# A change to a kernel

A Trainium2 kernel in raw Bass. Each change is traced through the code before it is run; then its result is given, and at the end why.

## The inputs

From the reference program:

~~~python
D_MODEL = 1024
BATCH = 1
SEQ = 256
DEPTH = 1
HEAD_DIM = 64
BRANCH_WIDTH = D_MODEL // 2
N_BRANCHES = 4
N_HEADS = BRANCH_WIDTH // HEAD_DIM
SSM_HEADS = N_HEADS
SSM_GROUPS = 2
SSM_STATE = 128
SSM_CONV = 4
SSM_CHUNK = 256
SSM_BC = SSM_GROUPS * SSM_STATE
SSM_CONV_DIM = BRANCH_WIDTH + 2 * SSM_BC
MOBA_BLOCK = 256
MOBA_TOPK = 3
MOBA_Q_CHUNK = 64
FOX_Q_BLOCK = 128
SWA_WINDOW = 128
SWA_KV_HEADS = 2
REL_BUCKETS = 32
REL_MAX_EXACT = REL_BUCKETS // 2
REL_MAX_DISTANCE = 1024
N_BIAS_HEADS = 2 * N_HEADS
D_FF = 256 * math.ceil(8 * D_MODEL / 3 / 256)
NORM_EPS = 1e-6
SPLIT_SIZES = (
    BRANCH_WIDTH,
    SSM_CONV_DIM,
    SSM_HEADS,
    3 * BRANCH_WIDTH,
    3 * BRANCH_WIDTH,
    N_HEADS,
    BRANCH_WIDTH,
    2 * SWA_KV_HEADS * HEAD_DIM,
    N_BRANCHES * D_MODEL,
)
D_IN_PROJ = sum(SPLIT_SIZES)
SPLIT_POINTS = [int(v) for v in np.cumsum(SPLIT_SIZES)[:-1]]
CHUNK = 64
Q_BLOCK = 128
N_MIX_HEADS = D_MODEL // HEAD_DIM
RWKV_DECAY_LORA = 64
def setup_inputs(seed=0):
    out = dict(first_inputs(seed))
    for name, value in second_inputs(seed + 1).items():
        if name != "x":
            out[name + "_2"] = value
    return out
def setup_inputs(seed=0):
    import zlib
    import numpy as np
    out = dict(_drawn_inputs(seed))
    spreads = {}
    factors = {'conv_b': 3.3,
     'sinks': 2.795,
     'rwkv_w2_2': 6.622,
     'rwkv_a0_2': 4.159,
     'rwkv_k_k_2': 118.866,
     'rwkv_k_a_2': 3.15,
     'rwkv_gn_g_2': 15.496,
     'rwkv_gn_b_2': 39.949,
     'mla_q_norm_g_2': 8.0,
     'mla_kv_norm_g_2': 8.0,
     'mla_q_qk_g_2': 8.0,
     'mla_k_qk_g_2': 8.0,
     'gdn_o_norm_g_2': 13.124,
     'ln_ffn_g_2': 3.564,
     'rwkv_r_k_2': 4.069}
    for name, (base, spread) in spreads.items():
        noise = np.random.default_rng([zlib.crc32(name.encode()), seed]).standard_normal(out[name].shape)
        drawn = base * np.exp(spread * noise) if base else spread * noise
        out[name] = jnp.asarray(drawn.astype(out[name].dtype))
    for name, factor in factors.items():
        out[name] = (out[name] * factor).astype(out[name].dtype)
    return out
~~~

## The kernel

This version passes the check below. Parts that the changes do not touch are left out, as marked.

~~~python
from contextlib import ExitStack
import concourse.bass as bass
from concourse import mybir
F32 = mybir.dt.float32
F32R = mybir.dt.float32r
I32 = mybir.dt.int32
ALU = mybir.AluOpType
ACT = mybir.ActivationFunctionType
AX_X = mybir.AxisListType.X
P = 128
S = 256
TT = S // P
D = 1024
KD = D // P
HD = 64
NH = 8
# ... lines 17 to 23 left out
RH = 6
# ... lines 25 to 62 left out
CONSTS = [("ident", 128), ("causal", 256), ("ssd_mask", 384), ("mla_mask", 256), ("ones", 256)]
TABLES = [("onehot", 384), ("table_mask", 384)]
def columns(table):
    at, out = 0, {}
# ... lines 67 to 74 left out
UNITS = [(b, h) for b in (2, 0, 1, 3) for h in range(NH)]
# ... lines 76 to 104 left out
           6: [("beta", 0), ("beta", 1), ("g_e",), ("g_k",)]}
PLACES = sorted((matrix(c, h), c, h) for c in range(2) for h in range(RH))
def inverse_names(fam):
    out = [(fam, "t0", g) for g in range(3)]
    out += [("av", 0), ("av", 1)] if fam == "rw" else []
    for lv in range(1, LEVELS):
        out += GDN_PRE.get(lv, []) if fam == "rw" else []
        out += [(fam, "p", lv, g) for g in range(3)]
        if lv < LEVELS - 1:
            out += [(fam, "t", lv, g) for g in range(3)]
        out += [(fam, "tt", lv, g) for g in range(3)]
    return out
SOLVE_RW = [("sa", 0), ("st",), ("gv_T", 0), ("gv_T", 1), ("gk_T",), ("r1", 0), ("r1", 1), ("sa", 1), ("y", 0), ("y", 1)]
POST_RW = [("gn_mean", 0), ("gn_mean", 1), ("gn_var", 0), ("gn_var", 1)]
GDN_MATS = [("decay", g) for g in range(3)] + [("gkk", g) for g in range(4)] + [("gqk", g) for g in range(4)]
SOLVE_G = [("du", 0), ("gst",), ("gr1", 0), ("gr1", 1), ("du", 1), ("o", 0), ("o", 1), ("o_ss", 0), ("o_ss", 1)]
FILLS += ring(MATS + inverse_names("rw") + SOLVE_RW + POST_RW
              + GDN_MATS + inverse_names("gd") + SOLVE_G, ALL8)
FILLS += norm_fills(3) + [(("down2", b), 4 + b) for b in range(4)]
FILL_AT = {name: k for k, (name, _) in enumerate(FILLS)}
FILL_USES = []
_seen = [0] * 8
for _name, _b in FILLS:
    FILL_USES.append(_seen[_b])
    _seen[_b] += 1
def build(nc, x, weights, params, params2, consts, tables, rel_bias, norm_final, positions, table_dram, out):
    with ExitStack() as ctx:
        def sb(name, shape, dt=F32):
            return ctx.enter_context(nc.sbuf_tensor(name, shape, dt))
        sems = {}
        def sem(name):
            if name not in sems:
                sems[name] = ctx.enter_context(nc.semaphore(name))
            return sems[name]
        places = {}
        def placed(name, shape):
            places[name] = (nc.sbuf_base + 31) // 32 * 32
            return sb(name, shape)
        def over(name, place, at, shape):
            return nc.alloc_sbuf_tensor_at(name, [P] + shape, F32R, offset=places[place] + 4 * at)
        rings = [sb(f"weights{i}", [P, SLOT]) for i in range(NRING)]
        X = sb("X", [P, TT, D])
        HN = placed("HN", [P, TT, D])
        HT = placed("HT", [P, KD, S])
        PRM = sb("PRM", [P, NP1])
        CST = sb("CST", [P, NC])
        NF = sb("NF", [P, D])
        RELB = sb("RELB", [32, 2 * NH])
# ... lines 153 to 159 stand in the diff
        OVER_HT, OVER_HN = over("OVER_HT", "HT", 0, [KD, S]), over("OVER_HN", "HN", 0, [KD, S])
        FIRST_HIGH, FIRST_LOW = over("FIRST_HIGH", "BIAS", 0, [KD, S]), over("FIRST_LOW", "BIAS", KD * S, [KD, S])
        IN2_HIGH, IN2_LOW = over("IN2_HIGH", "ARENA", 11008, [KD, S]), over("IN2_LOW", "ARENA", 13056, [KD, S])
        W_HIGH = [[over(f"W_HIGH{b}{i}", "ARENA", at, [PIECE]) for i, at in enumerate(ats)]
                  for b, ats in enumerate(((10240, 14336), (0, 2048), (2816, 4864)))]
        W_LOW = [[over(f"W_LOW{b}{i}", "ARENA", at, [PIECE]) for i, at in enumerate(ats)]
                 for b, ats in enumerate(((12288, 24064), (4096, 6144), (6912, 8960)))]
        HID1_HIGH, HID1_LOW = over("HID1_HIGH", "ARENA", 0, [FF1_KT, S]), over("HID1_LOW", "ARENA", 16384, [FF1_KT, S])
        HID2_HIGH, HID2_LOW = over("HID2_HIGH", "ARENA", 8192, [FF2_KT, S]), over("HID2_LOW", "ARENA", 16384, [FF2_KT, S])
        def area(at, *shape):
            n = 1
            for v in shape:
                n *= v
            a = ARENA[:, at:at + n]
            if len(shape) == 2:
                a = a.rearrange("p (a b) -> p a b", a=shape[0])
            return a
        def prm(name, j=0, n=1):
            a = PCOL[name][0] + j
            return PRM[:, a:a + n]
        P2 = BIAS[:, :, :].rearrange("p a b -> p (a b)")
        def prm2(name, j=0, n=1):
            a = P2COL[name][0] + j
            return P2[:, a:a + n]
        def cst(name):
            a, b = CCOL[name]
            return CST[:, a:b]
        TBL = ARENA[:, 8192:8192 + NT]
        def tbl(name):
            a, b = TCOL[name]
            return TBL[:, a:b]
        ident = cst("ident")
        ones = cst("ones")
        GT = area(0, TT, 4 * D)
        SG = area(5632, 2, 512)
        HF1 = area(6656, 2, 512)
        XBC = area(8192, 8, S)
        CQ1, CK1 = area(10240, 4, S), area(11264, 4, S)
        BQ1, BK1 = area(12288, 4, S), area(13312, 4, S)
        DQ1, DK1 = area(14336, 4, S), area(15360, S)
        CV1, BV1, DV1 = area(15616, TT, BW), area(16640, TT, BW), area(17664, TT, P)
        YB = [HN[:, 0, :].rearrange("p (t w) -> p t w", t=TT)] + [area(17920 + 1024 * i, TT, BW) for i in range(3)]
        SILZ = HN[:, 1, :].rearrange("p (t w) -> p t w", t=TT)
        CB = area(20992, 2, 384)
        XDT = area(21760, TT, BW)
        SB_, PB_, PT_ = area(22784, 2, 384), area(23552, 2, 384), area(24320, 2, 384)
        YT_HIGH = [over(f"YT_HIGH{i}", "ARENA", at, [4, S]) for i, at in enumerate((8192, 9216))]
        YT_LOW = [over(f"YT_LOW{i}", "ARENA", at, [4, S]) for i, at in enumerate((16384, 22016))]
# ... lines 208 to 261 left out
        def piece_parts(k):
            kind = PIECES[k][0]
            rows = {"branch": 4, "down1": 2, "down2": 2}.get(kind, KD)
            b = 1 if kind in ("in1", "out2", "ffn2", "down2") else 2 if kind == "in2" else 0
            n = rows * piece_source(k).shape[-1]
            return [t[b][k % 2][:, 0:n].rearrange("p (k n) -> p k n", k=rows) for t in (W_HIGH, W_LOW)]
        def piece_source(k):
            kind, i, j = PIECES[k]
            width = CHUNKS[CHUNK_AT[kind, i]][2]
            rows = {"branch": 4, "down1": width // D, "down2": width // D}.get(kind, KD)
            w = rings[weight_slots(kind, i)[0]][:, 0:width].rearrange("p (k n) -> p k n", k=rows)
            if kind in ("down1", "down2"):
                return w[:, 2 * j:2 * j + 2, :]
            n = 512 if kind == "branch" else 256
            return w[:, :, j * n:min((j + 1) * n, width // rows)]
        def wait_piece_used(eng, k):
            kind, i, j = PIECES[k]
            if (kind, i) in TOKEN_CHUNKS and j == 0:
                eng.wait_ge(sem("first_halves"), TOKEN_CHUNKS.index((kind, i)) + 1)
            elif kind in ("ffn1", "ffn2", "in1", "in2"):
                eng.wait_ge(sem("jobs_written"), JOB_AT[kind, i, j] + 1)
            elif kind == "branch":
                eng.wait_ge(sem("jobs_written"), JOB_AT[kind, i, 2 * j + 1] + 1)
            elif kind in ("out1", "out2"):
                eng.wait_ge(sem("jobs_written"), JOB_AT[kind, i, 1] + 1)
            elif PIECES[k + 1:k + 2] and PIECES[k + 1][0] == kind:
                eng.wait_ge(sem(kind + "_pieces_read"), pieces_before(kind, i, j, (kind,)))
            else:
                eng.wait_ge(sem("fills_written"), FILL_AT[kind, 3] + 1)
        def attention_units(n):
            return sum(1 for b, _ in ALL_UNITS[:n] if b != 0)
        ALL_UNITS = UNITS + [(4, h) for h in range(MH)]
        NU = len(UNITS)
        block = ctx.enter_context(nc.Block())
        @block.sync
        def _(sp):
            for k, (kind, i, width) in enumerate(CHUNKS):
                if k >= NRING:
                    was, n = CHUNKS[k - NRING][0:2]
                    if (was, n, 0) in PIECE_AT:
                        sp.wait_ge(sem("pieces_split"), max(PIECE_AT[p] for p in PIECES if p[:2] == (was, n)) + 1)
                    else:
                        sp.wait_ge(sem("jobs_written"), max(JOB_AT[j] for j in JOBS if j[:2] == (was, n)) + 1)
                if k == 1:
                    sp.wait_ge(sem("consts_in"), 16 * 3)
                src = weights[OFFSET[k]:OFFSET[k + 1]].rearrange("(p n) -> p n", p=P)
                sp.dma_start(rings[k % NRING][:, 0:width], src).then_inc(sem(f"weights_in{k % NRING}"), 16)
            for b in range(4):
                wait_fill_out(sp, ("down2", b))
                tt, dc = divmod(b, 2)
                sp.dma_start(out[0, tt * P:(tt + 1) * P, dc * 512:(dc + 1) * 512],
                             X[:, tt, dc * 512:(dc + 1) * 512]).then_inc(sem("out_stored"), 16)
            sp.wait_ge(sem("out_stored"), 16 * 4)
        SUMSQ, MEANSQ, RMS, RSTD = [STAT[:, 2 * i:2 * i + 2] for i in range(4)]
        NEGM, RSUM, RREC, ESINK = [STAT[:, 8 + 4 * i:12 + 4 * i].rearrange("p (u t) -> p u t", u=2) for i in range(4)]
        DTT = STAT[:, 24:40]
        NSINK = STAT[:, 40:48]
        EGC = STAT[:, 48:51]
# ... lines 320 to 326 stand in the diff
        def _(pe):
            state = {"fill": 0, "job": 0, "operand": None}
            def wait_operand(k):
                if state["operand"] is not None:
                    if k % 2 == 0:
                        wait_fill_out(pe, (*state["operand"], k // 2))
                    if k == KD - 1:
                        state["operand"] = None
            def open_fill(name):
                f = state["fill"]
                assert FILLS[f][0] == name, (FILLS[f], name)
                b = FILLS[f][1]
                if FILL_USES[f]:
                    pe.wait_ge(sem(f"fill_out{b}"), FILL_USES[f])
                return BK[b]
            def close_fill(ins):
                state["fill"] += 1
                ins.then_inc(sem("fills_written"), 1)
            def open_job(job):
                j = state["job"]
                assert JOBS[j] == job, (JOBS[j], job)
                if j >= 4:
                    pe.wait_ge(sem(f"job_out{j % 4}"), j // 4)
                return BK[j % 4]
            def close_job(ins):
                state["job"] += 1
                ins.then_inc(sem("jobs_written"), 1)
            def chunk(kind, i, k, n):
                slot, turn = weight_slots(kind, i)
                pe.wait_ge(sem(f"weights_in{slot}"), 16 * turn)
                return rings[slot][:, 0:k * n].rearrange("p (k n) -> p k n", k=k)
            def product_f(o, w, a, n=P):
                for k in range(KD):
                    wait_operand(k)
                    ins = pe.matmul(o, w[:, k, a:a + n], HT[:, k, :], start=(k == 0), stop=(k == KD - 1))
                return ins
            def product_t(o, w, tt, a, n, ks=range(KD)):
                for k in ks:
                    ins = pe.matmul(o, HT[:, k, tt * P:(tt + 1) * P], w[:, k, a:a + n],
                                    start=(k == 0), stop=(k == KD - 1))
                return ins
            def norm_transposes(n):
                banks = []
                for b in range(4):
                    banks.append(open_fill(("norm", n, b)))
                    state["fill"] += 1
                for tt in range(TT):
                    pe.wait_ge(sem(f"hn{tt}_ready"), n + 1)
                    for b in range(4):
                        for j in range(2):
                            k = 2 * b + j
                            ins = pe.transpose(banks[b][:, j * S + tt * P:j * S + (tt + 1) * P],
                                               HN[:, tt, k * P:(k + 1) * P], ident)
# ... lines 380 to 412 left out
                for j in range(2):
                    w = split_piece(kind, i, j)
                    for tt in range(TT):
                        if j == 0:
                            o = open_job((kind, i, tt))
                            state["job"] += (1 if tt == 0 else 0)
                        if late and j == 0:
                            pe.wait_ge(sem("y2_split"), 1)
                            product3(o[:, 0:S], [[part[:, k, tt * P:(tt + 1) * P] for k in range(5)] for part in (high, low)],
                                     [[part[:, k, :] for k in range(5)] for part in w], last=False)
                    for tt in range(TT):
                        o = job_bank((kind, i, tt))
                        if late and j == 0:
                            for k in range(5, KD):
                                pe.wait_ge(sem("y2_split"), k - 3)
                                ins = product3(o[:, 0:S], [[part[:, k, tt * P:(tt + 1) * P]] for part in (high, low)],
                                               [[part[:, k, :]] for part in w], first=False, last=(k == KD - 1))
                        else:
                            ins = product3(o[:, j * S:(j + 1) * S],
                                           [[part[:, k, tt * P:(tt + 1) * P] for k in range(KD)] for part in (high, low)],
                                           [[part[:, k, :] for k in range(KD)] for part in w])
                        if j:
                            ins.then_inc(sem("jobs_written"), 1)
                        elif tt:
                            ins.then_inc(sem("first_halves"), 1)
                state["job"] += 1
            pe.wait_ge(sem("params_in"), 16 * 2)
            norm_transposes(0)
            pe.wait_ge(sem("consts_in"), 16 * 3)
            o = open_fill(("table",))
            close_fill(pe.matmul(o[0:2 * NH, 0:384], RELB[:, :], tbl("onehot")[0:32, :], start=True, stop=True))
            first = (FIRST_HIGH, FIRST_LOW)
            stream = [[part[:, k, :] for k in range(KD)] for part in first]
            w = split_piece("in1", 0, 0)
            o = open_job(("in1", 0, 0))
            product3(o[:, 0:S], [[part[:, k, 0:P] for k in range(KD)] for part in w], stream)
            for tt in range(TT):
                ins = product3(o[:, S + tt * P:S + (tt + 1) * P],
                               [[part[:, k, tt * P:(tt + 1) * P] for k in range(KD)] for part in first],
                               [[part[:, k, P:2 * P] for k in range(KD)] for part in w])
            close_job(ins)
            w = split_piece("in1", 0, 1)
            o = open_job(("in1", 0, 1))
            close_job(product3(o[:, 0:S], [[part[:, k, :] for k in range(KD)] for part in w], stream))
            for i in (1, 2, 3):
                f_jobs_split("in1", i, *first)
                if i == 2:
# ... lines 460 to 466 stand in the diff
            for tt in range(TT):
                o = open_fill(("xs_T", tt))
                for k in range(4):
                    ins = pe.transpose(o[:, k * P:(k + 1) * P], XBC[:, k, tt * P:(tt + 1) * P], ident)
                close_fill(ins)
            for g in range(2):
                o = open_fill(("cb", g))
                pe.matmul(o[:, 0:S], XBC[:, 4 + g, 0:P], XBC[:, 6 + g, :], start=True, stop=True)
                close_fill(pe.matmul(o[:, S:384], XBC[:, 4 + g, P:S], XBC[:, 6 + g, P:S], start=True, stop=True))
            for i in range(4, 11):
                (t_jobs_split if ("in1", i) in TOKEN_CHUNKS else f_jobs_split)("in1", i, *first)
# ... lines 478 to 493 stand in the diff
                pb, t = HD * (h % 2), h // 2
                if br == 4:
                    q, k = QTm[0:QK, h, :], KTm[0:QK, h, :]
                elif br == 3:
                    pb, t = HD * (h // 4), h % 4
                    q, k = DQ1[pb:pb + HD, t, :], DK1[pb:pb + HD, :]
                else:
                    Q, K = (CQ1, CK1) if br == 2 else (BQ1, BK1)
                    q, k = Q[pb:pb + HD, t, :], K[pb:pb + HD, t, :]
                for (c0, c1, q0) in ((0, P, 0), (P, 384, P)):
# ... lines 504 to 512 stand in the diff
                    return
                pe.wait_ge(sem("probs_ready"), u + 1)
                n = attention_units(u)
                if n:
                    pe.wait_ge(sem("probsT_by_act"), n)
                for j in range(3):
                    ins = pe.transpose(BK[6][:, j * P:(j + 1) * P], PB_[:, u % 2, j * P:(j + 1) * P], ident)
                ins.then_inc(sem("probsT_written"), 1)
            def values(u):
                br, h = ALL_UNITS[u]
                if br == 0:
                    pe.wait_ge(sem("mix_by_pool"), u + 1 - attention_units(u + 1))
                else:
                    pe.wait_ge(sem("probsT_by_act"), attention_units(u + 1))
                if u >= 1:
                    pe.wait_ge(sem("heads_done"), u)
                V, a = {0: (XDT, h * HD), 1: (BV1, h * HD), 2: (CV1, h * HD), 3: (DV1, (h // 4) * HD),
                        4: (VM, h * HD)}[br]
                o = BK[7][:, (u % 2) * P:(u % 2 + 1) * P]
                pt = PT_[:, u % 2, :]
                pe.matmul(o[:, 0:HD], pt[:, 0:P], V[:, 0, a:a + HD], start=True, stop=True)
                pe.matmul(o[:, HD:2 * HD], pt[:, P:2 * P], V[:, 0, a:a + HD], start=True, stop=False)
                pe.matmul(o[:, HD:2 * HD], pt[:, 2 * P:3 * P], V[:, 1, a:a + HD], start=False, stop=True)\
                    .then_inc(sem("heads_written"), 1)
            for i in range(5, 11):
                wait_job_out(pe, ("in1", i, 0))
                wait_job_out(pe, ("in1", i, 1))
            for name in (("xs_T", 0), ("xs_T", 1), ("cb", 0), ("cb", 1)):
                wait_fill_out(pe, name)
            pe.wait_ge(sem("rows_ready"), 1)
            pe.wait_ge(sem("stream_by_pool"), 1)
            for u in range(NU + 1):
                if u < NU:
                    scores(u)
                if u >= 1:
                    probs_T(u - 1)
                if u < NU:
                    g, half = divmod(u, 2)
                    i, tt = divmod(g, 2)
                    w = chunk("gate", i, KD, 512)
                    o = open_job(("gate", i, tt)) if half == 0 else job_bank(("gate", i, tt))
                    ins = product_t(o[:, :], w, tt, 0, 512, range(4 * half, 4 * half + 4))
                    if half:
                        close_job(ins)
                if u >= 1:
                    values(u - 1)
            def branch_T(i):
# ... lines 560 to 562 left out
                for b in range(2):
                    o = open_fill(("y_T", i, b))
                    for j in range(2):
                        for tt in range(TT):
                            k = 2 * b + j
                            ins = pe.transpose(o[:, j * S + tt * P:j * S + (tt + 1) * P],
                                               YB[i][:, tt, k * P:(k + 1) * P], ident)
# ... lines 570 to 606 left out
            for b in range(4):
                o = open_fill(("mix_T", b))
                for j in range(2):
                    for tt in range(TT):
                        k = 2 * b + j
                        ins = pe.transpose(o[:, j * S + tt * P:j * S + (tt + 1) * P],
                                           HN[:, tt, k * P:(k + 1) * P], ident)
# ... lines 614 to 653 left out
            for t in range(2):
                pe.matmul(o[:, 0:S], ones[:, 0:P], SQM[:, t, :], start=(t == 0), stop=(t == 1))
            close_fill(pe.matmul(o[:, S:2 * S], ones[:, 0:P], SQM[:, 2, :], start=True, stop=True))
# ... lines 657 to 692 left out
            for n, src in enumerate((QM, KM)):
                for b in range(2):
                    o = open_fill(("mla_T", 2 * n + b))
                    for j in range(2):
                        for tt in range(TT):
                            ins = pe.transpose(o[0:QK, j * S + tt * P:j * S + (tt + 1) * P],
                                               src[:, tt * MH + 2 * b + j, :], ident)
# ... lines 700 to 723 left out
            for name, src in ((("b_T",), A3), (("k_T",), K3)):
                o = open_fill(name)
                for t in range(3):
                    ins = pe.transpose(o[:, t * P:(t + 1) * P], src[:, t, 0:P], ident)
                close_fill(ins)
            for c in range(2):
                o = open_fill(("v_T", c))
                for t in range(3):
                    ins = pe.transpose(o[:, t * P:(t + 1) * P], V3[:, t, c * P:(c + 1) * P], ident)
                close_fill(ins)
            o = open_fill(("yM_T",))
            for j in range(2):
                for tt in range(TT):
                    ins = pe.transpose(o[:, j * S + tt * P:j * S + (tt + 1) * P],
                                       YM[:, tt, j * P:(j + 1) * P], ident)
# ... lines 739 to 748 left out
            for kind, src in (("by_b", A3), ("by_k", K3)):
                for g in range(6):
                    o = open_fill((kind, g))
                    for n in range(2):
                        m, c, h = PLACES[2 * g + n]
                        pb, t, c0 = HD * (h % 2), h // 2, c * P
                        a, b = src[pb:pb + HD, t, :], both[pb:pb + HD, :, t * S:(t + 1) * S]
                        oo = o[:, n * S:(n + 1) * S].rearrange("p (q w) -> p q w", q=2)
                        pe.matmul(oo[:, :, HD:P], a[:, c0:c0 + P], b[:, :, c0 + HD:c0 + P], start=True, stop=True)
                        ins = pe.matmul(oo[0:HD, :, 0:HD], a[:, c0:c0 + HD], b[:, :, c0:c0 + HD], start=True, stop=True)
# ... lines 759 to 782 left out
            def delta_rule_part(lv):
# ... lines 784 to 787 left out
                elif lv == 6:
                    pe.wait_ge(sem("gdn_rows"), 1)
                    for o, t, last in tile_slots([("beta", 0), ("beta", 1)]):
                        ins = pe.matmul(o, pair_rows(t), SM8[0:RH, 0:S], start=True, stop=True)
                        if last:
                            close_fill(ins)
                    for name, a in ((("g_e",), 512 + P), (("g_k",), 768)):
                        o = open_fill(name)
                        for t in range(3):
                            ins = pe.matmul(o[:, t * P:(t + 1) * P], pair_rows(t), SM8[0:RH, a:a + P],
                                            start=True, stop=True)
                        close_fill(ins)
            def inverse(fam):
                for o, m, c, h, last in pairs(lambda g: (fam, "t0", g)):
# ... lines 802 to 804 left out
                    ins = pe.transpose(o, TTM[:, m, :], ident)
# ... lines 806 to 844 left out
            for c in range(2):
                o = open_fill(("gv_T", c))
                for t in range(3):
                    ins = pe.transpose(o[:, t * P:(t + 1) * P], GV[:, t, c * P:(c + 1) * P], ident)
                close_fill(ins)
            o = open_fill(("gk_T",))
            for t in range(3):
                ins = pe.transpose(o[:, t * P:(t + 1) * P], GKD[:, t, :], ident)
# ... lines 853 to 883 left out
            for o, m, c, h, last in pairs(lambda g: ("decay", g)):
                rows = SM8[0:RH, S + c * P:S + (c + 1) * P]
                pe.matmul(o, row_of(h, P, 1)[0:RH], rows, start=True, stop=False)
                ins = pe.matmul(o, rows, row_of(h, P, -1)[0:RH], start=False, stop=True)
# ... lines 888 to 948 left out
        def _(act):
# ... lines 950 to 1035 left out
            def take_fill(name, dst, n, scale=1.0, rows=P):
                o = fill_arrived(act, name)
                fill_out(act.activation(dst, o[0:rows, 0:n], ACT.Copy, scale=scale), name)
# ... lines 1039 to 1052 left out
            softplus_parts(0, SPT)
            act.activation(EALOG[0:NH, :], prm("a_log")[0:NH, :], ACT.Exp).then_inc(sem("a_ready"), 1)
# ... lines 1055 to 1069 left out
            def exps(u):
# ... lines 1071 to 1084 left out
                for tt, (c0, c1) in enumerate(((0, P), (P, 384))):
                    ins = act.activation(p[:, c0:c1], s[:, c0:c1], ACT.Exp, bias=NEGM[:, u % 2, tt:tt + 1],
# ... lines 1087 to 1217 left out
            for n, dst in enumerate((QTm, KTm)):
                for b in range(2):
                    take_fill(("mla_T", 2 * n + b), flat(dst[0:QK, 2 * b:2 * b + 2, :]), 512, rows=QK)
# ... lines 1221 to 1306 left out
        def _(dve):
            steps = [0]
            def link(ins):
                steps[0] += 1
                ins.then_inc(sem("dve_steps"), 1)
                dve.wait_ge(sem("dve_steps"), steps[0])
            def bc(ap, shape):
                return ap.to_broadcast(shape)
# ... lines 1315 to 1333 left out
            def split_low(k):
# ... lines 1335 to 1338 left out
                dve.tensor_tensor(low, piece_source(k), high.bitcast(F32), ALU.subtract)\
                    .then_inc(sem("pieces_split"), 1)
            def norm_gains(n):
                gain = [prm("norm_mix", 0, 8), prm("norm_ffn", 0, 8), prm("ln_mix", 0, 8), prm("ln_ffn", 0, 8)][n]
                high, low = {0: (FIRST_HIGH, FIRST_LOW), 2: (IN2_HIGH, IN2_LOW)}.get(n, (OVER_HT, OVER_HN))
                fill_arrived(dve, ("norm", n, 3))
                for b in range(4):
                    operand_high_arrived()
                    o = bank_of(("norm", n, b))
                    for j in range(2):
                        k = 2 * b + j
                        ins = dve.scalar_tensor_tensor(out=low[:, k, :], in0=o[:, j * S:(j + 1) * S],
                                                       scalar=gain[:, k:k + 1], in1=high[:, k, :].bitcast(F32),
                                                       op0=ALU.mult, op1=ALU.subtract)
                    fill_out(ins, ("norm", n, b))
            def take(job, dst, scale=1.0):
                o = job_arrived(dve, job)
                job_out(dve.tensor_scalar(dst, o[:, :], scale, None, ALU.mult), job)
            def softplus(k, src, t, dst):
                dve.scalar_tensor_tensor(out=t, in0=src, scalar=-1.0, in1=src, op0=ALU.mult, op1=ALU.min)\
                    .then_inc(sem("sp_minus_abs"), 1)
                dve.wait_ge(sem("sp_exp"), k + 1)
                dve.tensor_scalar(t, t, 1.0, None, ALU.add).then_inc(sem("sp_exp1"), 1)
                dve.wait_ge(sem("sp_ln"), k + 1)
                link(dve.scalar_tensor_tensor(out=dst, in0=src, scalar=0.0, in1=t, op0=ALU.max, op1=ALU.add))
            def conv_taps(n):
                job, half, _ = conv_tile(n)
                w, _ = conv_weights(n)
                if n < 8 and half == 0:
                    split_low(2 * job[1] + job[2] + 2)
                dve.wait_ge(sem("conv_tap"), n + 1)
                o = STG[:, STAGED[job] % 2, half * S:(half + 1) * S]
                for tap in (2, 1, 0):
                    d = 3 - tap
                    a = ACC[:, n % 2, d:S]
                    ins = dve.scalar_tensor_tensor(out=a, in0=o[:, 0:S - d], scalar=w[tap], in1=a,
                                                   op0=ALU.mult, op1=ALU.add)
                    if tap:
                        link(ins)
                ins.then_inc(sem("conv_sum"), 1)
            def conv_out(n):
                dve.wait_ge(sem("conv_tanh"), n + 1)
                dve.scalar_tensor_tensor(out=conv_tile(n)[2], in0=TH[:, n % 2, :], scalar=1.0, in1=ACC[:, n % 2, :],
                                         op0=ALU.add, op1=ALU.mult).then_inc(sem("conv_done"), 1)
            def convs(first, last):
                for n in range(first, last):
                    conv_taps(n)
                    if n > first:
                        conv_out(n - 1)
                conv_out(last - 1)
            dve.wait_ge(sem("params_in"), 16 * 2)
            dve.tensor_scalar(prm("conv_w", 0, 32), prm("conv_w", 0, 32), 0.5, None, ALU.mult)
# ... lines 1391 to 1396 stand in the diff
            dve.wait_ge(sem("consts_in"), 16 * 3)
            o = fill_arrived(dve, ("table",))
            fill_out(dve.tensor_tensor(PT_[0:2 * NH, 0, :], o[0:2 * NH, 0:384], tbl("table_mask")[0:2 * NH, :],
                                       ALU.add), ("table",))
            split_low(1)
            split_low(2)
            o = job_arrived(dve, ("in1", 0, 0))
            dve.tensor_copy(DK1, o[:, 0:S])
            job_out(dve.tensor_copy(DV1[:, :, :], o[:, S:2 * S].rearrange("p (t w) -> p t w", t=TT)), ("in1", 0, 0))
            split_low(3)
            o = job_arrived(dve, ("in1", 0, 1))
            dve.tensor_scalar(SPX[:, 0:S], o[0:NH, 0:S], prm("dt_bias")[0:NH, :], None, ALU.add)
            job_out(dve.tensor_scalar(SPX[:, S:2 * S], o[32:32 + NH, 0:S], prm("forget_bias")[32:32 + NH, :], -1.0,
                                      ALU.add, ALU.mult), ("in1", 0, 1))
            wait_job_out(dve, ("in1", 0, 0))
            wait_job_out(dve, ("in1", 0, 1))
            dve.sem_inc(sem("params_halved"), 1)
            softplus(0, SPX, SPT, SPX)
            dve.wait_ge(sem("a_ready"), 1)
# ... lines 1416 to 1428 stand in the diff
                o = fill_arrived(dve, ("xs_T", tt))
                src = o[:, :].rearrange("p (h w) -> p h w", h=NH)
                dst = [t[:, tt, :].rearrange("p (h w) -> p h w", h=NH) for t in (XDT, YB[0])]
                dve.tensor_tensor(dst[0], src, bc(DTT[:, tt * NH:(tt + 1) * NH].unsqueeze(2), [P, NH, HD]), ALU.mult)
                fill_out(dve.tensor_tensor(dst[1], src, bc(prm("d_skip", 0, NH).unsqueeze(2), [P, NH, HD]), ALU.mult),
                         ("xs_T", tt))
            for i, dst, scale in ((4, flat(CK1[:, 2:4, :]), 1.0), (5, CV1[:, 1, :], 1.0),
                                  (6, flat(DQ1[:, 2:4, :]), 0.125), (7, flat(BQ1[:, 2:4, :]), 0.125),
                                  (8, flat(BK1[:, 2:4, :]), 1.0), (9, BV1[:, 1, :], 1.0)):
                split_low(2 * i + 2)
                split_low(2 * i + 3)
                take(("in1", i, 1), dst, scale)
            for tt in range(TT):
                dve.wait_ge(sem("z_tanh"), tt + 1)
                o = job_bank(("in1", 10, tt))
                job_out(dve.scalar_tensor_tensor(out=SILZ[:, tt, :], in0=SILZ[:, tt, :], scalar=1.0, in1=o[:, :],
                                                 op0=ALU.add, op1=ALU.mult), ("in1", 10, tt))
            def bias_scores(u):
                br, h = ALL_UNITS[u]
                dve.wait_ge(sem("scores_written"), u + 1)
                if u >= 2:
                    dve.wait_ge(sem("probs_ready"), u - 1)
                o, s = BK[4 + u % 2], SB_[:, u % 2, :]
                if br == 0:
                    dve.tensor_tensor(s, o[:, 0:384], cst("ssd_mask"), ALU.add).then_inc(sem("scores_read"), 1)
                    return
                m = {1: BIAS[:, h, :], 2: cst("causal"), 3: BIAS[:, NH + h, :], 4: cst("mla_mask")}[br]
                init = NSINK[:, h:h + 1] if br == 3 else 3e38
                dve.tensor_tensor_reduce(s[:, 0:P], o[:, 0:P], m[:, P:S], -1.0, init, ALU.add, ALU.min,
                                         NEGM[:, u % 2, 0:1])
                dve.tensor_tensor_reduce(s[:, P:384], o[:, P:384], m, -1.0, init, ALU.add, ALU.min,
                                         NEGM[:, u % 2, 1:2]).then_inc(sem("scores_read"), 1)
            def finish_head(u):
                br, h = ALL_UNITS[u]
                dve.wait_ge(sem("heads_written"), u + 1)
                o = BK[7][:, (u % 2) * P:(u % 2 + 1) * P].rearrange("p (t w) -> p t w", t=TT)
                y = (YM if br == 4 else YB[br])[:, :, h * HD:(h + 1) * HD]
                if br == 0:
                    dve.tensor_tensor(y, o, y, ALU.add).then_inc(sem("heads_done"), 1)
                    return
                if br == 3:
                    link(dve.tensor_tensor(RSUM[:, u % 2, :], RSUM[:, u % 2, :], ESINK[:, u % 2, :], ALU.add))
                link(dve.reciprocal(RREC[:, u % 2, :], RSUM[:, u % 2, :]))
                dve.tensor_tensor(y, o, bc(RREC[:, u % 2, :].unsqueeze(2), [P, TT, HD]), ALU.mult)\
                    .then_inc(sem("heads_done"), 1)
            def normalise_ssd(u):
                if u == 17:
                    dve.wait_ge(sem("heads_done"), 16)
# ... lines 1477 to 1498 left out
            def take_y_T(i):
                for b in range(2):
                    o = fill_arrived(dve, ("y_T", i, b))
                    dve.wait_ge(sem("y_high"), 2 * i + b + 1)
                    for j in range(2):
                        k = 2 * b + j
                        ins = dve.scalar_tensor_tensor(out=YT_LOW[i % 2][:, k, :], in0=o[:, j * S:(j + 1) * S],
                                                       scalar=prm("ssm_norm", k) if i == 0 else 1.0,
                                                       in1=YT_HIGH[i % 2][:, k, :].bitcast(F32),
                                                       op0=ALU.mult, op1=ALU.subtract)
# ... lines 1509 to 1530 left out
            for b in range(4):
                operand_high_arrived()
                fill_out(dve.tensor_tensor(flat(OVER_HN[:, 2 * b:2 * b + 2, :]), bank_of(("mix_T", b))[:, :],
                                           flat(OVER_HT[:, 2 * b:2 * b + 2, :]).bitcast(F32), ALU.subtract), ("mix_T", b))
# ... lines 1535 to 1553 left out
            def hidden_low(high, low, tiles, src, n):
                dve.wait_ge(sem("hidden_high"), n + 1)
                dve.tensor_tensor(flat(low[:, tiles, :]), src, flat(high[:, tiles, :]).bitcast(F32), ALU.subtract)\
# ... lines 1557 to 1645 left out
            for t in range(3):
                for c in range(2):
                    ins = dve.tensor_tensor_scan(G3[:, t, c * P:(c + 1) * P], ones[:, 0:P],
# ... lines 1649 to 1651 left out
            link(dve.tensor_tensor(flat(GM).rearrange("p (m w) -> p m w", m=6), g4,
                                   bc(g4[:, :, HD - 1:HD], [P, 6, P]), ALU.subtract))
            dve.tensor_tensor(E3[:, :, :], GM[:, :, :], LW[:, :, :], ALU.subtract).then_inc(sem("decay_sums"), 1)
# ... lines 1655 to 1676 left out
            for n, (m, gain) in enumerate(((QM, "q_qk"), (KM, "k_qk"))):
# ... lines 1678 to 1681 left out
                for tt in range(TT):
# ... lines 1683 to 1691 left out
                    dve.tensor_tensor(a, r[0], r[1], ALU.subtract)
# ... lines 1693 to 1768 left out
            def delta_rule_part(lv):
# ... lines 1770 to 1782 left out
                elif lv == 4:
# ... lines 1784 to 1788 left out
                    for c in range(2):
                        ins = dve.tensor_tensor_scan(GCUM[:, c * P:(c + 1) * P], ones[0:RH, 0:P],
# ... lines 1791 to 1806 left out
            def start_inverse(groups=range(3)):
                for g in groups:
                    tt, at = TTM[:, 4 * g:4 * g + 4, :], AT[:, 4 * g:4 * g + 4, :]
                    link(dve.tensor_tensor(tt, at, bc(level_mask(0).unsqueeze(1), [P, 4, P]), ALU.mult))
                    dve.scalar_tensor_tensor(out=tt, in0=tt, scalar=-1.0, in1=bc(ident.unsqueeze(1), [P, 4, P]),
# ... lines 1812 to 1827 left out
            def inverse(fam):
                for lv in range(1, LEVELS):
# ... lines 1830 to 1838 left out
                    for part, t in (("t", TM), ("tt", TTM)):
                        if part == "t" and lv == LEVELS - 1:
                            continue
                        for g in range(3):
                            o = fill_arrived(dve, (fam, part, lv, g))
                            m = flat(t[:, 4 * g:4 * g + 4, :])
                            fill_out(dve.tensor_tensor(m, m, o[:, :], ALU.subtract), (fam, part, lv, g))
# ... lines 1846 to 1861 left out
            def subtract_state(name, rhs):
                for par in range(2):
# ... lines 1864 to 1866 left out
                    fill_out(dve.tensor_tensor(r, r, src, ALU.subtract), (name, par))
# ... lines 1868 to 1900 left out
            dve.tensor_tensor(OVER_HT[:, 0:5, :], YT2[:, 0:5, :], OVER_HN[:, 0:5, :].bitcast(F32), ALU.subtract)\
# ... lines 1902 to 1907 left out
            def last_low(t):
                dve.wait_ge(sem("y2_high"), 2 + t)
                dve.tensor_tensor(OVER_HT[:, 5 + t, :], YT2[:, 5 + t, :], OVER_HN[:, 5 + t, :].bitcast(F32), ALU.subtract)\
# ... lines 1911 to 1938 left out
        def _(pool):
            wait_fill_out(pool, ("table",))
            pool.dma_start(table_dram, PT_[0:2 * NH, 0, :].unsqueeze(1).to_broadcast([2 * NH, P, 384])).then_inc(sem("table_stored"), 16)
# ... lines 1942 to 1948 left out
            diagonal = bass.AP(tensor=table_dram.tensor, offset=table_dram.offset + P - 1,
                               ap=[[383, P], [P * 384, 2 * NH], [1, S]])
# ... lines 1951 to 1973 left out
            for tt in range(TT):
                pool.tensor_copy(KM[:, tt * MH:(tt + 1) * MH, NOPE:QK],
                                 KR[:, tt, :].unsqueeze(1).to_broadcast([P, MH, ROPE]))\
# ... lines 1977 to 1987 left out
def kernel(**inputs):
# ... lines 1989 to 2027 left out
    def rows(v, at=0):
# ... lines 2029 to 2031 left out
    p1 = {"norm_mix": cols(a["norm_mix"][0]), "norm_ffn": cols(a["norm_ffn"][0]), "ln_mix": cols(a["ln_mix_g_2"][0]),
          "ln_ffn": cols(a["ln_ffn_g_2"][0]), "conv_w": cols(a["conv_w"][0]), "conv_b": cols(a["conv_b"][0]),
          "ssm_norm": cols(a["ssm_norm_w"][0]), "dt_bias": rows(a["dt_bias"][0]), "a_log": rows(a["a_log"][0]),
          "forget_bias": rows(a["forget_bias"][0], 32), "sinks": spread(a["sinks"][0]), "d_skip": spread(a["d_skip"][0])}
# ... lines 2036 to 2047 left out
    p2 = {"mu": cols(mu), "w0": cols(a["rwkv_w0_2"][0]), "a0": cols(a["rwkv_a0_2"][0]), "k_k": cols(a["rwkv_k_k_2"][0]),
          "k_a": cols(a["rwkv_k_a_2"][0]), "r_k": cols(a["rwkv_r_k_2"][0].reshape(-1)), "gn_g": cols(a["rwkv_gn_g_2"][0]),
          "gn_b": cols(a["rwkv_gn_b_2"][0]), "q_norm": cols(a["mla_q_norm_g_2"][0]), "kv_norm": cols(a["mla_kv_norm_g_2"][0]),
          "g_conv": cols(a["gdn_conv_w_2"][0]), "g_alog": rows(a["gdn_a_log_2"][0]), "g_dtb": rows(a["gdn_dt_bias_2"][0]),
# ... lines 2052 to 2066 left out
    table_mask[0:NH] = np.where(dist >= 0, 0.0, NEG)
    table_mask[NH:2 * NH] = np.where((dist >= 0) & (dist < P), 0.0, NEG)
    after = np.where(key >= t, 0.0, NEG)
    c = {"ident": np.eye(P), "causal": np.where(P + t >= key, 0.0, NEG),
         "ssd_mask": np.concatenate([after, after[:, 0:P]], axis=1),
         "mla_mask": np.where(key // 64 <= (P + t) // 64, 0.0, NEG), "ones": np.ones((P, S)), "onehot": onehot,
# ... lines 2073 to 2084 left out
    args.append(nc.dram_tensor("bias_rows_dram", (2 * NH, P, 384), F32, kind="Internal").ap())
# ... lines 2086 to 2089 left out
~~~

## The check

Each version is built for the chip and then run in the instruction-level simulator with its race detector on. The run must end, and the outputs must be finite and agree with the reference within bounds. A version can fail by a data race, a semaphore race, a deadlock, NaN or inf, wrong values, a read of memory that it has not written, or a refusal by the build. The simulator fills memory that was never written with NaN and refuses most reads of bytes that still belong to an earlier tile.

## Change 1, to the kernel above

~~~diff
--- before.py
+++ after.py
@@ -153,7 +153,10 @@
         POS = sb("POS", [P, TT], I32)
         BIAS = placed("BIAS", [P, 2 * NH, S])
         STAT = sb("STAT", [P, 64])
-        SM8 = sb("SM8", [NH, 1792])
+        SM8 = placed("SM8", [P, 1792])
+        DECAY_PARTS = over("DECAY_PARTS", "SM8", 1280, [512])
+        PICK = [placed(f"PICK{i}", [P, NH]) for i in range(2)]
+        PICK = [over(f"PICK_PARTS{i}", f"PICK{i}", 0, [NH]) for i in range(2)]
         negident = sb("negident", [P, P])
         one_minus_mu = sb("one_minus_mu", [P, 11])
         ARENA = placed("ARENA", [P, 26112])
@@ -320,7 +323,7 @@
         EALOG = STAT[:, 51:52]
         QKSS = area(22500, 16)
         POSF = area(22516, 2)
-        SPX, DECAY, ACUM, FCUM, SPT = [SM8[:, a:b] for a, b in ((0, 512), (512, 768), (768, 1024), (1024, 1280), (1280, 1792))]
+        SPX, DECAY, ACUM, FCUM, SPT = [SM8[0:NH, a:b] for a, b in ((0, 512), (512, 768), (768, 1024), (1024, 1280), (1280, 1792))]
         BETA, GCUM, EGCUM, EKEND, GAX, GSPT, GLOG = [SM8[0:RH, a:b] for a, b in (
             (0, 256), (256, 512), (512, 768), (768, 896), (1024, 1280), (1280, 1536), (1536, 1792))]
         @block.tensor
@@ -460,7 +463,7 @@
                     pe.wait_ge(sem("dt_ready"), 1)
                     o = open_fill(("dt_T",))
                     for tt in range(TT):
-                        ins = pe.matmul(o[:, tt * NH:(tt + 1) * NH], SM8[:, tt * P:(tt + 1) * P],
+                        ins = pe.matmul(o[:, tt * NH:(tt + 1) * NH], SM8[0:NH, tt * P:(tt + 1) * P],
                                         ident[0:NH, 0:NH], start=True, stop=True)
                     close_fill(ins)
             pe.wait_ge(sem("conv_done"), 8)
@@ -478,16 +481,18 @@
             def row_of(h, n, sign):
                 a = ident if sign > 0 else negident[:, :]
                 return a[0:NH, h:h + 1].to_broadcast([NH, n])
+            def both_parts(h, n, sign):
+                return PICK[0 if sign > 0 else 1][:, h:h + 1].to_broadcast([P, n])
             def scores(u):
                 br, h = ALL_UNITS[u]
                 if u >= 2:
                     pe.wait_ge(sem("scores_read"), u - 1)
                 o = BK[4 + u % 2]
                 if br == 0:
-                    a = SM8[:, 768:768 + S]
+                    a = DECAY_PARTS[:, 0:S]
                     for (c0, c1, s0) in ((0, S, 0), (S, 384, P)):
-                        pe.matmul(o[:, c0:c1], row_of(h, P, 1), a[:, s0:S], start=True, stop=False)
-                        ins = pe.matmul(o[:, c0:c1], a[:, s0:s0 + P], row_of(h, c1 - c0, -1),
+                        pe.matmul(o[:, c0:c1], both_parts(h, P, 1), a[:, s0:S], start=True, stop=False)
+                        ins = pe.matmul(o[:, c0:c1], a[:, s0:s0 + P], both_parts(h, c1 - c0, -1),
                                         start=False, stop=True)
                     ins.then_inc(sem("scores_written"), 1)
                     return
@@ -504,9 +509,9 @@
                     n = c1 - c0
                     ins = pe.matmul(o[:, c0:c1], q[:, q0:q0 + P], k[:, 0:n], start=True, stop=(br != 2))
                     if br == 2:
-                        cum = SM8[:, 1024:1280]
-                        pe.matmul(o[:, c0:c1], cum[:, q0:q0 + P], row_of(h, n, 1), start=False, stop=False)
-                        ins = pe.matmul(o[:, c0:c1], row_of(h, P, -1), cum[:, 0:n], start=False, stop=True)
+                        cum = DECAY_PARTS[:, S:2 * S]
+                        pe.matmul(o[:, c0:c1], cum[:, q0:q0 + P], both_parts(h, n, 1), start=False, stop=False)
+                        ins = pe.matmul(o[:, c0:c1], both_parts(h, P, -1), cum[:, 0:n], start=False, stop=True)
                 ins.then_inc(sem("scores_written"), 1)
             def probs_T(u):
                 if ALL_UNITS[u][0] == 0:
@@ -1391,6 +1396,8 @@
             dve.tensor_scalar(prm("conv_b", 0, 8), prm("conv_b", 0, 8), 0.5, None, ALU.mult)
             dve.tensor_scalar(NSINK, prm("sinks", 0, 8), -1.0, None, ALU.mult)
             link(dve.tensor_scalar(negident[:, :], ident, -1.0, None, ALU.mult))
+            dve.tensor_tensor(PICK[0][:, :], ident[:, 0:NH], ident[:, 32:32 + NH], ALU.add)
+            dve.tensor_tensor(PICK[1][:, :], negident[:, 0:NH], negident[:, 32:32 + NH], ALU.add)
             norm_scale(0)
             split_low(0)
             norm_gains(0)
@@ -1416,13 +1423,17 @@
             dve.tensor_scalar(DECAY, SPX[:, 0:S], EALOG[0:NH, :], -1.0, ALU.mult, ALU.mult).then_inc(sem("dt_ready"), 1)
             dve.wait_ge(sem("dt_ready"), 1)
             dve.tensor_tensor_scan(ACUM, ones[0:NH, :], DECAY, 0.0, ALU.mult, ALU.add)
-            dve.tensor_tensor_scan(FCUM, ones[0:NH, :], SPX[:, S:2 * S], 0.0, ALU.mult, ALU.subtract)\
-                .then_inc(sem("rows_ready"), 1)
+            link(dve.tensor_tensor_scan(FCUM, ones[0:NH, :], SPX[:, S:2 * S], 0.0, ALU.mult, ALU.subtract))
             convs(0, 8)
             o = fill_arrived(dve, ("dt_T",))
             fill_out(dve.tensor_copy(DTT, o[:, 0:TT * NH]), ("dt_T",))
             split_low(8)
             split_low(9)
+            rows = SM8[0:NH, 768:1280]
+            link(dve.tensor_scalar(DECAY_PARTS[:, :], ones[:, 0:1].to_broadcast([P, 512]), 0.0, None, ALU.mult))
+            link(dve.tensor_copy(DECAY_PARTS[0:NH, :], rows))
+            dve.tensor_tensor(DECAY_PARTS[32:32 + NH, :], rows, DECAY_PARTS[0:NH, :].bitcast(F32), ALU.subtract)\
+                .then_inc(sem("rows_ready"), 1)
             take(("in1", 3, 1), flat(CQ1[:, 2:4, :]), 0.125)
             wait_fill_out(dve, ("dt_T",))
             for tt in range(TT):
~~~

### Trace

**Step 1. Inventory.**
- Hunk 1: `SM8` goes from `[NH, 1792]` to a placed `[P, 1792]`. `DECAY_PARTS` is an F32R alias of columns 1280:1792. Two placed `[P, NH]` buffers with F32R aliases form `PICK`.
- Hunk 2: `SPX, DECAY, ACUM, FCUM, SPT` become slices of `SM8[0:NH]`.
- Hunk 3: the `dt_T` matmul reads `SM8[0:NH, ...]`.
- Hunks 4 and 5: `both_parts` is new. The rank-one terms of `scores` for br 0 and br 2 use `DECAY_PARTS` and `PICK` over 128 partitions, into banks 4 and 5.
- Hunk 6: VectorE writes `PICK`.
- Hunk 7: the `FCUM` scan becomes a `link`. Three instructions fill `DECAY_PARTS`, and `rows_ready` moves to the last.

**Step 2. Space and placement.** A small tile already costs its row bytes on all partitions, so `SM8` stays at 7168 B. Growth is 2 × 32 = 64 B. Printed buffers in bytes:
- X, HN and HT 24576; PRM (95 columns) about 384; CST 5120; NF 4096; RELB 64; POS up to 32
- BIAS 16384; STAT 256; SM8 7168; negident 512; one_minus_mu up to 64; PICK 64; ARENA 104448

These total 163168. `SLOT` and `NRING` are left out. The gate chunk needs 8 × 512 = 4096 floats, so three such rings would give 49152 and a total of 212320, against about 212,800. That is only an estimate, since the ring sizes are not shown. The certain fact is 64 more bytes, and about 500 would remain under it.

Does each alias match its base? `placed` rounds `sbuf_base` up to 32 just before allocating, as for HN and ARENA. `PICK{i}` is 32 B, and 1280 + 512 = 1792 ends exactly at `SM8`'s row end.

**Step 3. Do the shape changes leave an old use wrong?** `dt_T` contracts `SM8[0:NH]` with `ident[0:NH, 0:NH]`, 8 against 8. Printed GDN uses take `SM8[0:RH, ...]`, and `row_of(...)[0:RH]` still exists for them. `SPX` and `SPT` keep 8 partitions, matching `o[0:NH, 0:S]` and `prm("dt_bias")[0:NH, :]`. Shapes agree.

**Step 4. PICK values.** Column h of `ident[:, 0:8]` is 1 at partition h, and column h of `ident[:, 32:40]` is 1 at partition 32+h. The sum selects both; h=0 gives partitions 0 and 32, h=7 gives 7 and 39. `PICK[1]` is the negative, zeros elsewhere. Is `negident` complete when read? It is written under `link(...)`, whose wait precedes both adds. Is `ident` loaded? PE transposes with `ident` in `norm_transposes(0)` after `params_in` alone, and VectorE also waits `params_in` 32; the DMA lines themselves are left out. Both adds have SBUF inputs starting at partition 0, so neither starts in differing quadrants.

**Step 5. Filling DECAY_PARTS.** It covers the bytes of `SPT`. Who may still use `SPT`? In `softplus(0, SPX, SPT, SPX)`, VectorE waits `sp_ln` ≥ 1, the printed handshake for ScalarE's last pass over `SPT`, then reads `SPT` in a linked instruction. The clearing write comes later on VectorE, after another link, so both earlier users are finished.

The source is `SM8[0:NH, 768:1280]`: ACUM 768:1024 and FCUM 1024:1280, with no shared byte with 1280:1792. Same-engine reads after writes need a semaphore on VectorE, according to the Trainium skill's VectorE page. The FCUM scan is linked, and its link also covers the ACUM scan before it because the queue is strict FIFO. Clear is linked, copy is linked, and only then does the subtraction read `DECAY_PARTS[0:NH]`. The clear's write and the subtraction's write at partitions 32:40 are ordered by the same links.

Operands: the subtraction reads two SBUF inputs at partition 0 and writes at 32. The quadrant hazard concerns the two inputs, which share quadrant 0; the start at 32 is a quadrant start. `ones[:, 0:1]` times 0.0 is finite and covers all 128 partitions, so partitions 8:31 and 40:127 hold zero and never unwritten bytes.

**Step 6. Values.** Partitions 0:8 hold the F32R-rounded row, 32:40 the remainder, rounded again. Multiplying by 1.0 and summing restores high + low, the split `product3` applies elsewhere. Br 0, first block: `both_parts(h, 128, 1)` stationary with `a[:, 0:256]` moving gives +ACUM[h, s]. `a[:, 0:128]` stationary with `both_parts(h, 256, -1)` moving gives −ACUM[h, t] across the row. The second block has c1−c0 = 128, with columns 128:256. Br 2: cum starts at column 256 of the alias, which is `SM8` column 1280+256 = 1536 and holds the FCUM parts because the copy took ACUM first. For q0=0 the result is +cum[q] over n=128, then −cum[k]; for q0=128, n=256. Signs match the removed lines.

**Step 7. PE legality and PSUM.** Each new matmul has F32R on both sides, fp32 output, K=128, at most 256 columns. All printed writers of the aliases name F32R outputs. Br 2 mixes an fp32 q·k product with F32R terms in one group; accumulation works on PSUM fp32 words, and all three write the same 128 partitions and columns. Start and stop flags are unchanged, except that the objects differ. For odd h, q sits at partitions 64:128, and the full-height terms now include those rows. The previous terms used rows 0:8, a different row tile, so the change introduces no extra row-tile pair. For a zero-step F32R operand, the Trainium skill does not say anything against it; the old lines used the same zero-step shape in fp32.

**Step 8. Moved `rows_ready`.** PE waits on it once, after the in1 chunks, the `xs_T` and `cb` fills and `wait_job_out` for i=5..10. VectorE now signals after `split_low(9)`, before `take(("in1", 3, 1))`. Do any of its preceding waits need PE to be past `rows_ready`? `convs(0, 8)`, the `dt_T` fill and `split_low(8)` and `(9)` sit at the same place in VectorE's order as before, and PE issues their work earlier. The takes for i=5..9 follow the signal on VectorE, so no cycle. Any ScalarE or GpSimd wait on this semaphore is in left-out lines. The count stays 1. The signal also covers `PICK`, issued earlier on VectorE.

**Step 9. End of life.** `GSPT` and `GLOG` rewrite 1280:1792 on partitions 0:6. The last PE read of `DECAY_PARTS` is in br 0 and br 2 scores, among the first 16 of `UNITS`. `normalise_ssd` at u=17 waits `heads_done` 16, so VectorE is past those reads before the later delta-rule phase. Br 4 never takes either branch.

**Step 10. Weighing.** No fault is established on the printed lines. The riskiest new access is PE's read of all 128 partitions of `DECAY_PARTS` over former `SPT`. It is closed by the linked clear, the linked copy and `rows_ready` on the final subtraction. What remains is builder rules for broadcast F32R operands and a left-out waiter. The forecast is a pass.

Verdict before the run: it passes the check (chance of passing: 83 in 100).

### Result

The version passed the check. It also gave the right result on a Trainium2 chip.

## Why change 1 passed

A near version failed with a data race:

~~~text
PsumBankConflict: PSUM bank conflict (core 0): PE WRITE(bank5) and the earlier PE WRITE(bank5) both use PSUM bank 5, partitions 0-31, and nothing orders them: the earlier instruction is PE instruction #1098 and engine PE is only synchronized with PE instructions through #1087. PSUM collision: two Tensor Engine matmuls from different row tiles (stationary operands at SBUF partitions 64 and 0, tiling mode 64x128) write the same PSUM bank quadrant (partitions 0-127 and 0-127) without ordering. The PE array runs different row tiles of one tiling mode concurrently; on trn2 this is NRT error 1004 (PSUM_COLLISION) at 4 or more fp32 columns per matmul and silently wrong sums at 1-2 columns.
[cut]
~~~

From that version to this one (the hunks that bear on the fault; one other is left out):

~~~diff
--- before.py
+++ after.py
@@ -483,5 +483,5 @@
                 return a[0:NH, h:h + 1].to_broadcast([NH, n])
             def both_parts(h, n, sign):
-                return PICK[0 if sign > 0 else 1][0:40, h:h + 1].to_broadcast([40, n])
+                return PICK[0 if sign > 0 else 1][:, h:h + 1].to_broadcast([P, n])
             def scores(u):
                 br, h = ALL_UNITS[u]
@@ -510,5 +510,5 @@
                     ins = pe.matmul(o[:, c0:c1], q[:, q0:q0 + P], k[:, 0:n], start=True, stop=(br != 2))
                     if br == 2:
-                        cum = DECAY_PARTS[0:40, S:2 * S]
+                        cum = DECAY_PARTS[:, S:2 * S]
                         pe.matmul(o[:, c0:c1], cum[:, q0:q0 + P], both_parts(h, n, 1), start=False, stop=False)
                         ins = pe.matmul(o[:, c0:c1], both_parts(h, P, -1), cum[:, 0:n], start=False, stop=True)
@@ -1397,6 +1397,6 @@
             dve.tensor_scalar(NSINK, prm("sinks", 0, 8), -1.0, None, ALU.mult)
             link(dve.tensor_scalar(negident[:, :], ident, -1.0, None, ALU.mult))
-            dve.tensor_tensor(PICK[0][0:40, :], ident[0:40, 0:NH], ident[0:40, 32:32 + NH], ALU.add)
-            dve.tensor_tensor(PICK[1][0:40, :], negident[0:40, 0:NH], negident[0:40, 32:32 + NH], ALU.add)
+            dve.tensor_tensor(PICK[0][:, :], ident[:, 0:NH], ident[:, 32:32 + NH], ALU.add)
+            dve.tensor_tensor(PICK[1][:, :], negident[:, 0:NH], negident[:, 32:32 + NH], ALU.add)
             norm_scale(0)
             split_low(0)
@@ -1431,5 +1431,5 @@
             split_low(9)
             rows = SM8[0:NH, 768:1280]
-            link(dve.tensor_scalar(DECAY_PARTS[0:40, :], ones[0:40, 0:1].to_broadcast([40, 512]), 0.0, None, ALU.mult))
+            link(dve.tensor_scalar(DECAY_PARTS[:, :], ones[:, 0:1].to_broadcast([P, 512]), 0.0, None, ALU.mult))
             link(dve.tensor_copy(DECAY_PARTS[0:NH, :], rows))
             dve.tensor_tensor(DECAY_PARTS[32:32 + NH, :], rows, DECAY_PARTS[0:NH, :].bitcast(F32), ALU.subtract)\
~~~

For odd `h` in branch 2, `q` and `k` start at partition 64 with 64 rows. That product opens a group in bank `4 + u % 2`, and the forget terms then accumulate into the same columns. With `DECAY_PARTS[0:40, S:2 * S]` and a 40-row `both_parts`, the near version made those terms start at partition 0. The message reports bank 5, stationary operands at partitions 64 and 0, and tiling mode 64x128: two row tiles of one mode writing one bank unordered. The pair is likely the `q`/`k` product and the first forget term of an odd head; the message gives an instruction number, not a source line.

The message states the rule: row tiles of one tiling mode run concurrently. The Trainium skill's PSUM page likewise reports the collision for different row tiles of one mode. `DECAY_PARTS[:, S:2 * S]` and `.to_broadcast([P, n])` now span all 128 rows, so the forget term is no second row tile in the 64-row mode. The earlier 8-row terms also started at partition 0; likely their smaller tile height put them in another mode.

Full height adds rows that must be finite. The clear of `DECAY_PARTS[:, :]` and the full-height `PICK` adds write them, and only rows `h` and `32+h` are picked.

The trace in hindsight. The forecast was right, but step 7, which should have decided it, passed over the real risk for a poor reason. It says the old terms used "a different row tile, so the change introduces no extra row-tile pair". The old terms were indeed at another row tile, but that does not clear the new ones: the 40-row terms started at partition 0 too and collided. The operand height, through the tiling mode, decides, and the step never derives the mode. No other false step was found. Steps 5 and 6 soundly close the zero rows and the values. Steps 2 and 8 rested partly on left-out ring sizes and waiters; the result settles the fit, the F32R broadcast operands and the moved `rows_ready` for this kernel, with the chip run agreeing on values.

To carry over. When a change alters the row count of a matmul that shares a PSUM group with another, work out each one's start partition and tiling mode. If the heights now give one mode with different row tiles, the writes can collide, and if rows are added, check that both operands are written there.
